# A change to a kernel

A Trainium2 kernel in Tile. Each change is traced through the code before it is run; then its result is given, and at the end why.

## The inputs

From the reference program:

~~~python
D_MODEL = 1024
BATCH = 1
SEQ = 1024
DEPTH = 2
N_A = DEPTH // 2
N_B = DEPTH - N_A
CHUNK = 128
D_GATE = D_MODEL
N_GROUPS = 8
GROUP_DIM = D_GATE // N_GROUPS
N_HEADS = 8
HEAD_DIM = 64
V_DIM = 2 * HEAD_DIM
QK_WIDTH = N_HEADS * 2 * HEAD_DIM
V_WIDTH = N_HEADS * V_DIM
Q_BLOCK = 128
D_FF = int(math.ceil(8 * D_MODEL / 3 / 256) * 256)
EPS = 1e-6
kernel_name = "yoco_gmlp_diffattn_alibi_swiglu"
_drawn_inputs = setup_inputs
def setup_inputs(seed: int = 0) -> dict:
    key = jax.random.key(seed)
    ks = jax.random.split(key, 20)
    f32 = jnp.float32
    def w(k, shape, fan_in):
        return jax.random.normal(k, shape, f32) * (fan_in ** -0.5)
    def gain(k, shape):
        return 1.0 + 0.05 * jax.random.normal(k, shape, f32)
    return {
        "x": jax.random.normal(ks[0], (BATCH, SEQ, D_MODEL), f32),
        "a_norm": gain(ks[1], (N_A, D_MODEL)),
        "a_w_in": w(ks[2], (N_A, D_MODEL, 2 * D_GATE), D_MODEL),
        "a_v_norm": gain(ks[3], (N_A, D_GATE)),
        "a_w_sp": w(ks[4], (N_A, N_GROUPS, CHUNK, CHUNK), CHUNK),
        "a_b_sp": 1.0 + 0.1 * jax.random.normal(ks[5], (N_A, N_GROUPS, CHUNK), f32),
        "a_w_out": w(ks[6], (N_A, D_GATE, D_MODEL), D_GATE),
        "ffn_norm": gain(ks[7], (DEPTH, D_MODEL)),
        "ffn_w_gu": w(ks[8], (DEPTH, D_MODEL, 2 * D_FF), D_MODEL),
        "ffn_w_down": w(ks[9], (DEPTH, D_FF, D_MODEL), D_FF),
        "kv_norm": gain(ks[10], (D_MODEL,)),
        "kv_w": w(ks[11], (D_MODEL, QK_WIDTH + V_WIDTH), D_MODEL),
        "b_norm": gain(ks[12], (N_B, D_MODEL)),
        "b_w_q": w(ks[13], (N_B, D_MODEL, QK_WIDTH), D_MODEL),
        "b_lambda": 0.1 * jax.random.normal(ks[14], (N_B, 4, HEAD_DIM), f32),
        "b_subln": gain(ks[15], (N_B, V_DIM)),
        "b_w_o": w(ks[16], (N_B, V_WIDTH, D_MODEL), V_WIDTH),
        "final_norm": gain(ks[17], (D_MODEL,)),
    }
def setup_inputs(seed=0):
    import zlib
    import numpy as np
    out = dict(_drawn_inputs(seed))
    spreads = {}
    factors = {'b_norm': 2.912}
    for name, (base, spread) in spreads.items():
        noise = np.random.default_rng([zlib.crc32(name.encode()), seed]).standard_normal(out[name].shape)
        drawn = base * np.exp(spread * noise) if base else spread * noise
        out[name] = __import__('jax').numpy.asarray(drawn.astype(out[name].dtype))
    for name, factor in factors.items():
        out[name] = (out[name] * factor).astype(out[name].dtype)
    return out
~~~

## The kernel

This version passes the check below. Parts that the changes do not touch are left out, as marked.

~~~python
import math
from contextlib import ExitStack, contextmanager
import concourse.bass as bass
import concourse.tile as tile
from concourse import mybir
from concourse.masks import make_identity
from concourse._compat import with_exitstack
F32 = mybir.dt.float32
F32R = mybir.dt.float32r
BF16 = mybir.dt.bfloat16
AF = mybir.ActivationFunctionType
ALU = mybir.AluOpType
PSUM = bass.MemoryType.PSUM
P = 128
D = 1024
S = 1024
KD = D // P
NT = S // P
# ... lines 19 to 26 left out
class Tensor:
# ... lines 28 to 33 left out
    def _keep(self, i):
        if self.kept is not None:
            self.kept.append(i.ins)
        return i
    @staticmethod
    def note(store, name, i):
        store.setdefault(name, []).append(i.ins)
    @contextmanager
    def keep(self, store, name):
        before = self.kept
# ... lines 44 to 47 left out
    def order(self, store, names):
        line = [i for n in names for i in store[n]]
        info = mybir.DependencyInfo(mybir.DependencyClass.NoSync, mybir.DependencyReason.DATA)
        for a, b in zip(line, line[1:]):
            self.tc.add_manual_dep(b, a.name, info, reason="order of issue")
@with_exitstack
def trunk(ctx, tc, out, x, a_norm, w_z, w_u, gv, w_spT, b_sp, w_out, ffn_norm, w_gu, w_down,
          kv_norm, w_k, w_v, b_norm, w_q, b_lambda, b_subln, w_o, final_norm):
    nc = tc.nc
    V, A, G = nc.vector, nc.scalar, nc.gpsimd
    T = Tensor(tc, nc.tensor)
    def pool(stack, name, bufs=1, **kw):
        return stack.enter_context(tc.tile_pool(name=name, bufs=bufs, reuse_waits="tile", **kw))
    def right(stack, name, bufs=1):
        return pool(stack, name, bufs, side="right")
    const = ctx.enter_context(tc.tile_pool(name="const", bufs=1))
# ... lines 64 to 70 left out
    mhalf = const.tile([P, 1], F32, name="mhalf")
    V.memset(mhalf, -0.5)
# ... lines 73 to 75 left out
    A.activation(junk[:, :1], mhalf, AF.Gelu_apprx_tanh)
# ... lines 77 to 91 left out
    def rstd_of(ss, scale, name):
# ... lines 93 to 95 left out
        G.tensor_tensor(r, m, mhalf, op=ALU.pow)
        return r
    HALF = (slice(0, 512), slice(512, 1024))
    marks = {}
    class Norm:
        def __init__(self, c, acc, sq):
            self.c, self.n, self.acc, self.sq, self.parts = c, c.stop - c.start, acc, sq, []
        def add(self, x, last=False):
            part = self.acc if not self.parts else self.sq()
            A.activation(part, x[:, self.c], AF.Square)
            if not self.parts or last == "part":
                self.parts.append(part)
            else:
                return (V if last else G).tensor_tensor(self.acc, self.acc, part, op=ALU.add)
        def finish(self, col, row, name=None):
            nt = self.n // P
            with T.keep(line, name and name + ("col",)):
                for j in range(nt):
                    for i, p in enumerate(self.parts):
                        T.matmul(col[:, j:j + 1], p[:, j * P:j * P + P], mean, start=i == 0, stop=i == len(self.parts) - 1)
            m = sm.tile([P, 4], F32, name="nm4")
            i = V.tensor_scalar(m[:, :nt], col[:, :nt], EPS, None, ALU.add)
# ... lines 118 to 124 stand in the diff
            return r
    def scale(x, c, row, gain=None):
        n = c.stop - c.start
        if gain is None:
            return V.tensor_tensor(x[:, c], x[:, c], row[:, :n], op=ALU.mult)
        return V.scalar_tensor_tensor(x[:, c], x[:, c], gain, row[:, :n], ALU.mult, ALU.mult)
    def split(hi, lo, src):
        A.copy(hi, src)
        return V.tensor_tensor(lo, src, hi.bitcast(F32), op=ALU.subtract)
    def new_hT(*pools):
        hi, lo = [], []
        for h in range(2):
            hp = pools[h % len(pools)]
            hi.append(hp.tile([P, KD, 512], F32R, name="hT_hi", tag="hT"))
            lo.append(hp.tile([P, KD, 512], F32R, name="hT_lo", tag="hT"))
        return hi, lo
    class Pieces:
        def __init__(self, raw_pool, raw_tag, w_pools, pattern):
            self.raw, self.raw_tag, self.w, self.pattern, self.n = raw_pool, raw_tag, w_pools, pattern, 0
        def __call__(self, ap, gain=None, raw=None, parts=1):
# ... lines 145 to 151 left out
            lo = p.tile([P, 1024], F32R, name="w_lo")
            if gain is None:
                for i in range(parts):
                    c = slice(i * 1024 // parts, (i + 1) * 1024 // parts)
                    split(hi[:, c], lo[:, c], raw[:, c])
            elif gain.shape[1] == 2:
                for k in range(2):
                    c = slice(k * 512, k * 512 + 512)
                    A.activation(hi[:, c], raw[:, c], AF.Copy, scale=gain[:, k:k + 1])
                    i = V.scalar_tensor_tensor(lo[:, c], raw[:, c], gain[:, k:k + 1], hi[:, c].bitcast(F32), ALU.mult, ALU.subtract)
                    T.note(line, ("vlo", self.n), i)
            else:
                v = raw.rearrange("p (k c) -> p k c", c=P)
                G.tensor_tensor(v, v, gain.unsqueeze(2).broadcast_to([P, KD, P]), op=ALU.mult)
                for i in range(parts):
                    c = slice(i * 1024 // parts, (i + 1) * 1024 // parts)
                    split(hi[:, c], lo[:, c], raw[:, c])
            return hi, lo
    def mm3(ps, terms, name=None):
# ... lines 171 to 176 left out
    line = {}
    def proj_rows(mmp, hT, get_piece, ncb, post, name, skip=0):
        hi, lo = hT
        for cb in range(ncb):
            ws = [get_piece(cb, kp) for kp in range(4)]
            for t in range(0 if cb else skip, NT):
# ... lines 183 to 185 left out
                for k in range(KD):
                    wh, wl = ws[k // 2]
                    cs = slice((k % 2) * 512, (k % 2) * 512 + 512)
                    terms.append(((hi[h][:, k, c], lo[h][:, k, c]), (wh[:, cs], wl[:, cs])))
                mm3(ps, terms, (name, cb, t))
                post(cb, t, ps)
    x_v = x.rearrange("(k p) s -> k p s", p=P)
    out_v = out.rearrange("(k p) s -> k p s", p=P)
    fgains = []
    xscr = [tc.dram_tile([NT, P, D], F32, name=f"xscr{i}") for i in range(4)]
    ascr = [tc.dram_tile([7, NF // 2, P, 512], F32, name=f"ascr{i}") for i in range(2)]
    vscr = tc.dram_tile([H, P, NT, 2 * P], F32R, name="vscr")
    oscr = tc.dram_tile([2, P, H, S], F32R, name="oscr")
# ... lines 199 to 207 stand in the diff
            hi, lo = {}, {}
            early_at = "T3" if layer else "T4"
            for n in ("B11", "B21", "T1", "T2", "B22", "T3", "T4"):
# ... lines 211 to 217 stand in the diff
                    A.copy(near, src)
                A.copy(hi[n][:, k], src)
                src = src if near is None else near
                T.note(line, ("lo", layer, n, k), V.tensor_tensor(lo[n][:, k], src, hi[n][:, k].bitcast(F32), op=ALU.subtract))
            h0, h1 = HALF
            def difference(name, to, a, b):
                T.note(line, ("d", layer) + name, (V if name == ("T2", 3) else G).tensor_tensor(to, a, b, op=ALU.subtract))
                return to
            sources = {
                "B11": lambda k: entry.scale(k, 0), "B21": lambda k: entry.scale(k + 4, 0), "B22": lambda k: entry.scale(k + 4, 1),
                "T1": lambda k: difference(("T1", k), xt[k][:, h0], entry.scale(k, 1), xt[k][:, h0]),
                "T2": lambda k: difference(("T2", k), xt[k][:, h0], xt[k + 4][:, h1], xt[k][:, h0]),
                "T3": lambda k: difference(("T3", k), xt[k][:, h1], xt[k + 4][:, h1], xt[k][:, h1]),
                "T4": lambda k: difference(("T4", k), xt[k][:, h0], xt[k + 4][:, h0], xt[k][:, h0])}
# ... lines 232 to 236 left out
            with tc.high_priority(offset=AHEAD):
                for n in ("B11", "B21", "B22", "T1", "T2"):
                    for k in range(4):
                        put(n, k, sources[n](k), stage() if n[0] == "T" else None)
            if layer:
                names = [("scale", 1, 0, k) for k in range(KD)] + [("lo", 1, n, k) for n in ("B11", "B21") for k in range(4)]
                for i, m in zip((3, 7, 11, 14, 17), range(3, KD)):
                    names.insert(i, ("sum", 1, 1, m))
                T.order(line, names)
            else:
                T.order(line, [("outlo", 2, 0), ("sum", 0, 0, 0), ("sum", 0, 0, 1), ("outlo", 2, 1), ("sum", 0, 0, 2), ("sum", 0, 0, 3), ("outlo", 2, 2)])
                wl = lambda i: ("outlo", 6, i)
                sc = lambda k: ("scale", 0, 0, k)
# ... lines 250 to 257 stand in the diff
                    T.note(line, name, split(w[:, 0], w[:, 1], src))
                    return w
                near = stage().rearrange("p (k c) -> p k c", c=P)[:, :src.shape[1]]
                A.copy(near, src)
                A.copy(w[:, 0], src)
                T.note(line, name, V.tensor_tensor(w[:, 1], near, w[:, 0].bitcast(F32), op=ALU.subtract))
                return w
            def multiply(ps, w, b, start, name):
                for k in range(4):
                    with T.keep(line, name + (k,)):
                        T.matmul(ps, w[:, 0, k], hi[b][:, k], start=start and k == 0, stop=False, skip_group_check=not start)
                        T.matmul(ps, w[:, 0, k], lo[b][:, k], start=False, stop=False, skip_group_check=not start)
                        T.matmul(ps, w[:, 1, k], hi[b][:, k], start=False, stop=k == 3, skip_group_check=not start)
# ... lines 271 to 274 left out
            def sums(j, gu):
                raw = (raw1 if n_raw[0] % 2 else raw0).tile([P, 2, 2, 4, P], F32, name="graw")
                n_raw[0] += 1
                nc.sync.dma_start(out=raw.rearrange("p a b k c -> p (a b k c)"), in_=w_gu[layer, j, gu])
                a11, a12, a21, a22 = raw[:, 0, 0], raw[:, 0, 1], raw[:, 1, 0], raw[:, 1, 1]
                s4, s3, s2, s1 = (sp.tile([P, 4, P], F32, name=n) if j or not gu else early[:, i]
                                  for i, n in enumerate(("S4", "S3", "S2", "S1")))
                T.note(line, ("S1", layer, j, gu), G.tensor_tensor(s1, a21, a22, op=ALU.add))
                T.note(line, ("S2", layer, j, gu), G.tensor_tensor(s2, s1, a11, op=ALU.subtract))
                T.note(line, ("S3", layer, j, gu), G.tensor_tensor(s3, a11, a21, op=ALU.subtract))
                return a11, a12, a22, s1, s2, s3, s4
            def sum4(j, gu, a12, s2, s4):
                T.note(line, ("S4", layer, j, gu), G.tensor_tensor(s4, a12, s2, op=ALU.subtract))
            def store(j, g, u, place=None):
                (G if j else V).tensor_tensor(g, g, u, op=ALU.mult)
                if place is not None:
                    nc.sync.dma_start(out=ascr[place, j], in_=g)
            def store_sums(j, a11, a12, a21, a22, room):
                s1, s2, s3, s4 = room
                for to, x, y, op_, place in ((s1, a12, a22, ALU.add, 1), (s2, s1, a11, ALU.subtract, 2), (s3, a11, a12, ALU.subtract, 4),
                                             (s4, a21, s2, ALU.subtract, 3)):
                    G.tensor_tensor(to, x, y, op=op_)
                    nc.sync.dma_start(out=ascr[place, j], in_=to)
            def unit(gu, res):
                def product(ps, src, b, start):
                    multiply(ps, weight(src, ("w", layer, 0, gu, b)), b, start, (layer, 0, gu, b))
                a11, a12, a22, s1, s2, s3, s4 = sums(0, gu)
                sum4(0, gu, a12, s2, s4)
                SRC[gu] = {"T3": s3, "T4": a22}
                Z, Y, X = (p.tile([P, 512], F32, name="mm") for p in mmp)
                product(X, a11, "B11", True)
                c11 = snap(f"c11{gu}", X, 2 - gu)
                yield
                product(Y, a12, "B21", True)
                T.note(line, ("c11", layer, 0, gu), V.tensor_tensor(c11, c11, Y, op=ALU.add))
                yield
                product(Y, s4, "B22", True)
                c12 = snap(f"c12{gu}", Y)
                yield
                product(Z, s1, "T1", True)
                c22 = snap(f"c22{gu}", Z)
# ... lines 316 to 324 stand in the diff
            SUMS, SRC = {}, {}
            def finer(n):
                src = [xt[k + (4 if n == "B21" else 0)][:, h0] for k in range(4)]
                halves = lambda t: t.rearrange("p (k c) -> p k c", k=2)
                names = iter(("c211", "c121", "c210", "c211"))
                f, o = {}, {}
                def room(i):
                    f[i] = halves(xt[i][:, h1] if n == "B21" else op.tile([P, 512], F32, name=next(names)))
                def total(i, x, y):
                    for k in range(2):
# ... lines 335 to 341 stand in the diff
                    room(i)
                total(0, lambda k: src[k][:, q1], lambda k: src[k][:, q0])
                total(2, lambda k: src[k + 2][:, q1], lambda k: src[k][:, q1])
                total(1, lambda k: src[k + 2][:, q1], lambda k: f[0][:, k])
                if n == "T4":
                    parts(0)
                room(3)
                total(3, lambda k: src[k + 2][:, q0], lambda k: f[1][:, k])
                for i in range(n == "T4", 4):
                    parts(i)
                q = lambda k, c: (hi[n][:, k, c], lo[n][:, k, c])
                SUMS[n] = {1: q(slice(0, 2), q0), 2: q(slice(2, 4), q0), 3: q(slice(2, 4), q1), 5: o[0], 6: o[1], 7: o[2], 4: o[3]}
            class Finer:
                def __init__(self, j, n, ag, au, ends):
# ... lines 356 to 359 left out
                    self.s1 = ps["s1"].tile([P, 2, P], F32, name="s1")
                    G.tensor_tensor(self.s1, a21, a22, op=ALU.add)
                    w = weight(ag, ("w", layer, j, n, 1))
                    self.w = {1: w[:, :, 0:2], 2: w[:, :, 2:4]}
                    G.tensor_tensor(a21, a11, a21, op=ALU.subtract)
                    G.tensor_tensor(a11, self.s1, a11, op=ALU.subtract)
                    G.tensor_tensor(a12, a12, a11, op=ALU.subtract)
                def weights(self, i):
                    if i == 5:
                        self.w[5] = weight(self.s1, ("w", layer, self.j, self.n, 5))
# ... lines 370 to 372 left out
                def mul(self, i):
                    ps, start = self.ps[i], i == 1 or i == 2 and self.n == "B21"
# ... lines 375 to 381 left out
            def pair(j):
                c0, c1 = slice(0, 256), slice(256, 512)
                A_ = [sums(j, gu) for gu in range(2)]
                Z, X = ([mmp[i].tile([P, 512], F32, name="mm") for _ in range(n)] for i, n in ((0, 1), (2, 2)))
                W = mmp[0].tile([P, 2, 256], F32, name="mm")
                Z.append(mmp[0].tile([P, 512], F32, name="mm"))
                def product(ps, src, b, gu, start):
                    multiply(ps, weight(src, ("w", layer, j, gu, b)), b, start, (layer, j, gu, b))
                def add(c, ps):
                    V.tensor_tensor(c, c, ps, op=ALU.add)
                (a11g, a12g, a22g, s1g, s2g, s3g, s4g), (a11u, a12u, a22u, s1u, s2u, s3u, s4u) = A_
                product(X[0], a11g, "B11", 0, True)
                c11g = snap("c110", X[0], 2)
                product(Z[0], s1g, "T1", 0, True)
                c22g = snap("c220", Z[0])
                sum4(j, 0, a12g, s2g, s4g)
                product(X[0], s2g, "T2", 0, False)
                c12g = snap("c120", X[0])
                product(X[1], a11u, "B11", 1, True)
                c11u = snap("c111", X[1])
                product(X[0], s3g, "T3", 0, False)
                add(c22g, X[0])
                product(Z[0], s4g, "B22", 0, False)
                add(c12g, Z[0])
                product(Z[1], s1u, "T1", 1, True)
                c22u = snap("c221", Z[1])
                sum4(j, 1, a12u, s2u, s4u)
# ... lines 409 to 414 stand in the diff
                fb = Finer(j, "T4", a22g, a22u, (X[0][:, c0], X[1][:, c0]))
                x = fb.mul(1)
                fb.mul(2)
                c21g = snap("c210", X[0])
                add(c21g[:, c0], x)
                product(X[1], s2u, "T2", 1, False)
                c12u = snap("c121", X[1])
                c21u = op.tile([P, 512], F32, name="c211")
                if j == 1:
                    names = [("d", layer, "T4", 3), ("f", layer, "B21")] + [(s, layer, 1, 0) for s in ("S1", "S2", "S3")]
                    T.order(line, names + [("S1", layer, 1, 1), ("S4", layer, 1, 0), ("f", layer, "T4")])
                for f, cg, cu in ((fa, c11g, c11u), (fb, c21g, c21u)):
# ... lines 427 to 438 left out
                product(X[1], s3u, "T3", 1, False)
                add(c22u, X[1])
                for f, cg, cu in ((fa, c11g, c11u), (fb, c21g, c21u)):
                    f.weights(7)
                    x = f.mul(7)
                    if f is fa:
                        both = cu.rearrange("p (i c) -> p i c", i=2)
                        V.tensor_tensor(both, both, x.unsqueeze(1).broadcast_to([P, 2, 256]), op=ALU.add)
# ... lines 447 to 456 left out
                product(Z[1], s4u, "B22", 1, False)
# ... lines 458 to 463 left out
            for b in ("B11", "B21", "B22", "T1", "T2"):
                for gu in range(2):
                    with tc.high_priority(offset=2 * AHEAD):
                        next(first[gu])
                    names += [(layer, 0, gu, b, k) for k in range(4)]
            for n, at in zip(("col", "row"), ((1, "B11", 0), (1, "B11", 2)) if layer else ((1, "B11", 1), (1, "B11", 3))):
                names.insert(names.index((layer, 0, *at)) + 1, (f"x{layer}", 1, n))
            T.order(line, names)
            for n in ("T3", "T4"):
                ws = [weight(SRC[gu][n], ("w", layer, 0, gu, n)) for gu in range(2)]
                if n == early_at:
                    hi[n] = ps[n].tile([P, 4, 512], F32R, name=n + "h", tag="early")
                for k in range(4):
                    put(n, k, sources[n](k), stage())
                for gu in range(2):
# ... lines 479 to 496 stand in the diff
            c21 = op.tile([P, 512], F32, name="c210")
            A.activation(c21, X, AF.Silu)
            store(0, c11, d11, 0)
            store(0, c22, d22, 6)
            store(0, c12, d12)
            store(0, c21, X1, 5)
            d21 = op.tile([P, 512], F32, name="c211")
            store_sums(0, c11, c12, c21, c22, (d22, d12, d11, d21))
            for j in range(1, NF // 2):
                pair(j)
    class Steps:
        def __init__(self, half, *parts):
# ... lines 509 to 524 left out
    def ffn_down(layer, ascr, xscr, ending):
        half = NF // 2
        with ExitStack() as st:
# ... lines 528 to 532 left out
            if layer:
# ... lines 534 to 536 left out
                w2_p, a0_p = home(pool, "w2"), home(pool, "a0")
# ... lines 538 to 540 left out
            else:
                w2_p, a0_p, w2b_p, a0b_p = (home(pool, n) for n in ("w2", "a0", "w2b", "a0b"))
# ... lines 543 to 548 left out
            W2 = Steps(half, (w2_p, "w2", 5), (w2b_p, "w2b", 6))
# ... lines 550 to 558 left out
            def split(p, src, name, o=None):
                o = p.tile([P, 2, 512], F32R, name="cut") if o is None else o
                A.copy(o[:, 0], src)
                T.note(line, name + ("lo",), V.tensor_tensor(o[:, 1], src, o[:, 0].bitcast(F32), op=ALU.subtract))
                return o
            def operands(acts, ws, name, keep=()):
                return [(split(ca_p, acts[i], name, *keep[2 * i:2 * i + 1]), split(cw_p, ws[i], name, *keep[2 * i + 1:2 * i + 2]))
                        for i in range(half)]
            def multiply(ps, ops, start, c=slice(0, 512), whole=None, name=None):
                n = len(ops)
                whole = n if whole is None else whole
                order = [(i, m) for i in range(whole) for m in range(4)] + [(i, m) for m in range(4) for i in range(whole, n)]
                for at, (i, m) in enumerate(order):
# ... lines 572 to 577 left out
            def product(ps, acts, ws, start, name, then=None, whole=None):
                name = ("product", layer, name)
                ops = operands(acts, ws, name)
                if then is not None:
                    to, x, y = then
                    for i in range(half):
                        s = V.tensor_tensor(to[i], x[i], y[i], op=ALU.subtract)
                        T.order({0: [line[name + ("lo",)][2 * i + 1], s.ins]}, [0])
                multiply(ps, ops, start, whole=whole, name=name)
            def add(ps, half, cb, c=slice(0, 512), after=None, name=None):
                for m in range(4):
                    d = xt[cb * 4 + m][:, half * 512 + c.start:half * 512 + c.stop]
                    i = V.tensor_tensor(d, d, ps[m][:, c], op=ALU.add)
                    if name:
                        T.note(line, ("add", layer, name, m), i)
                    if after:
                        after(cb * 4 + m)
# ... lines 595 to 602 left out
            with tc.issue_after(load(A0, act(2)).ins):
                xt = new_x(xscr)
            add(X, 0, 0)
            Z = four(psp[1])
# ... lines 607 to 616 left out
            note = lambda half, q=None: lambda k: end.add(half, k, q)
            add(Z, 0, 1, after=note(0), name=3)
            Y = four(psp[1])
            product(Y, A0, W4, True, 4, (W4, W4, W2))
            T.order({0: line["add", layer, 3, 0] + line["product", layer, 4, "lo"][2:3]}, [0])
            add(Y, 0, 0, after=note(0))
# ... lines 623 to 625 left out
            add(X, 1, 1, after=note(1), name=5)
            keep = []
            if layer:
                for p, name, n in ((w2_p, "w2", 2), (w2b_p, "w2b", 3), (a0_p, "a0", 2), (a0b_p, "a0b", 3), (w3_p, "w3", 5), (more_p, "more", 1)):
# ... lines 630 to 632 left out
            T.order({0: line["add", layer, 5, 0] + line["operands", layer, "lo"][2 + 2 * layer:3 + 2 * layer]}, [0])
# ... lines 634 to 638 left out
            for q, c in enumerate(end.cols):
                multiply(X, ops, False, c, 0 if q else half - 3, ("down", layer, q))
                add(X, 1, 0, c, note(1, q), ("last", q))
# ... lines 642 to 645 left out
            if layer:
                def adds(q):
                    x, a = ([(n, m) for m in range(4)] for n in (("add", 1, ("last", q)), ("acc", 1, q)))
# ... lines 649 to 651 left out
                for k in range(5, NT):
                    at = names.index(("gscale", 1, 0, k - 2))
                    names[at:at] = [("acc", 1, q, k) for q in range(2)]
                T.order(line, names)
                T.order(line, [("operands", 1, "lo")] + adds(0) + adds(1))
                first = line["dscale", 1]
                T.order({0: line["acc", 1, 1, 2] + first[:2] + line["down", 1, 2, "mean"] + first[2:] + line["dscale", 2]}, [0])
            return xt
    class Ending:
        def __init__(self, xt, pool, psum, place, layer, cols, spill=None, gain=None):
# ... lines 662 to 666 left out
            acc = pool.tile([P, 2, 512], F32, name="acc", tag="acc", bufs=1)
            sq = self.sq = lambda: pool.tile([P, 512], F32, name="sq", tag="sq")
            self.norms, self.rows = [Norm(HALF[0], acc[:, 0], sq)], {}
            for c in cols:
                self.norms.append(Norm(slice(512 + c.start, 512 + c.stop), acc[:, 1, c], lambda n=c.stop - c.start: sq()[:, :n]))
        def add(self, half, k, q=None):
            norms = self.norms[1:] if half else self.norms[:1]
            for j in range(len(norms)) if q is None else [q]:
                n = norms[j]
                if self.spill is not None:
                    marks["spill"] = nc.sync.dma_start(out=self.spill[k, :, n.c], in_=self.xt[k][:, n.c]).ins
                last = half and (k == 3 or len(self.cols) > 1 and k < 4)
                i = n.add(self.xt[k], "part" if k == 3 and q and q == len(self.cols) - 1 else last)
                if half and i:
                    T.note(line, ("acc", self.layer, j, k), i)
            if half == 0 and k == 3:
                marks["first"] = marks.get("spill")
        def finish(self, i):
            banks = (1, 2) if i == 1 and self.spill is None else (0, 3)
            cp, self.rows[i] = (self.psum[b].tile([P, 512], F32, name="dn", tag="d") for b in banks)
            self.norms[i].finish(cp, self.rows[i], ("down", self.layer, i))
        def pregain(self, i, ks):
            for k in ks:
                x = self.xt[k][:, self.norms[i].c]
                A.activation(x, x, AF.Copy, scale=self.gain[:, k:k + 1])
        def scale(self, i):
            c, row = self.norms[i].c, self.rows[i]
# ... lines 694 to 701 left out
            for k in range(NT):
                x = self.xt[k][:, c]
                to = x if y is None else y[:, k]
                if k in own:
                    T.note(line, ("gscale", self.layer, i, k), G.tensor_tensor(to, x, near[:, :n], op=ALU.mult))
                elif self.gain is None:
                    V.tensor_tensor(to, x, row[:, :n], op=ALU.mult)
                else:
                    T.note(line, ("dscale", i), V.scalar_tensor_tensor(to, x, self.gain[:, k:k + 1], row[:, :n], ALU.mult, ALU.mult))
                if self.spill is None:
                    if y is None:
                        nc.sync.dma_start(out=out_v[k, :, c], in_=to)
                    elif k % 2:
                        nc.sync.dma_start(out=out_v[k - 1:k + 1, :, c].rearrange("k p s -> p k s"), in_=y[:, k - 1:k + 1])
    class Entry:
        def __init__(self, layer, xt, norms, spill, col, row):
            self.layer, self.xt, self.norms, self.spill, self.col, self.row = layer, xt, norms, spill, col, row
            self.n, self.rows, self.names = [0, 0], {}, []
        def post(self, h, m, ps):
            x = self.xt[m]
# ... lines 722 to 730 stand in the diff
        def scale(self, k, h):
            T.note(line, ("scale", self.layer, h, k), scale(self.xt[k], HALF[h], self.rows[h], fgains[self.layer][:, k:k + 1]))
            return self.xt[k][:, HALF[h]]
    first = ExitStack()
    with ExitStack() as front:
        hp = [right(front, f"hT{h}", 2) for h in (1, 0)][::-1]
        rowp = pool(first, "row0", 2, space=PSUM)
        mmp = pool(front, "mm0", 4, space=PSUM)
        scp = pool(front, "sc0", 1, space=PSUM)
        hT = new_hT(*hp)
        zp = pool(front, "z", 2)
        gp = pool(front, "gmlp")
# ... lines 743 to 746 left out
        rawp = pool(front, "raw0", 3)
# ... lines 748 to 754 left out
        warm = scp.tile([P, 4, 2, P], F32, name="sc")
# ... lines 756 to 758 left out
        norms = [Norm(HALF[h], tp.tile([P, 512], F32, name=f"acc{h}", tag=("vh", "vl")[h]), sq) for h in range(2)]
        wz = []
        for k in range(KD):
            load_x(k, 0)
            if k == 0:
                ag = col(a_norm, KD, "ag")
# ... lines 765 to 767 left out
        for k in range(KD):
            norms[0].add(xt[k])
        rz, rrow = [], gp.tile([P, S], F32, name="rrow")
        def rows_of(h):
            c, r = (rowp.tile([P, 512], F32, name="row") for _ in range(2))
            rz.append(norms[h].finish(c, r))
            A.copy(rrow[:, HALF[h]], r)
        rows_of(0)
        for k in range(KD):
            load_x(k, 1)
            split_x(k, 1)
            norms[1].add(xt[k])
        bspb = bcast(gp, b_sp, "bspb")
        gvc = col(gv, KD, "gvc")
        fgains += [col(ffn_norm[layer], KD, f"fgain{layer}") for layer in range(2)]
        wsp_raw = rawp.tile([P, 1024], F32, name="raw")
        nc.sync.dma_start(out=wsp_raw, in_=w_spT)
        for g in range(H):
            gs = slice(g * P, g * P + P)
            G.affine_select(out=wsp_raw[:, gs], in_=wsp_raw[:, gs], pattern=[[1, P]],
                            compare_op=ALU.is_ge, fill=0.0, base=0, channel_multiplier=-1)
        sp = gp.tile([P, H, 2, P], F32R, name="sp")
        split(sp[:, :, 0], sp[:, :, 1], wsp_raw.rearrange("p (g c) -> p g c", c=P))
        z = [zp.tile([P, 4, D], F32, name="z") for _ in range(2)]
        def spatial(h):
            for g in range(H):
# ... lines 794 to 796 left out
                split(vh, vl, z[h][:, :, gs])
                ps = scp.tile([P, 4, 2, P], F32, name="sc")
# ... lines 799 to 801 left out
                V.scalar_tensor_tensor(z[h][:, :, gs], ps[:, :, 0], gvc[:, g:g + 1], bspb[:, gs].unsqueeze(1).broadcast_to([P, 4, P]),
# ... lines 803 to 819 left out
        for k in range(KD):
            wh, wl = wz[k // 2]
            cs = slice((k % 2) * 512, (k % 2) * 512 + 512)
            for t in range(4):
# ... lines 824 to 826 left out
                T.matmul(pss[t], hT[1][0][:, k, c], wh[:, cs], start=False, stop=k == KD - 1)
# ... lines 828 to 831 left out
        def both_halves(w, act, post):
            order = (4, 5, 6, 7, 0, 1, 2, 3)
            kept = {}
            for h in range(2):
                for n, m in enumerate(order if not h else (3, 2, 1, 0, 7, 6, 5, 4)):
# ... lines 837 to 840 left out
                    mm3(ps, [((wh[:, k * P:k * P + P], wl[:, k * P:k * P + P]), (act[0][h][:, k], act[1][h][:, k]))
                             for k in range(KD)])
                    post(h, m, ps)
        def post_u(h, g, ps):
# ... lines 845 to 848 left out
            G.tensor_tensor(z[h][:, :, gs], z[h][:, :, gs], u.rearrange("p (j c) -> p j c", c=P), op=ALU.mult)
        both_halves(w_u, hT, post_u)
        A.activation(junk[:, :1], z[1][:, 0, S - P:S - P + 1], AF.Silu)
# ... lines 852 to 857 left out
        norms = [Norm(HALF[h], tp.tile([P, 512], F32, name=f"acc{h}", tag=("vh", "vl")[h]), sq) for h in range(2)]
        tr = lambda h: rowp.tile([P, 512], F32, name="row")
        to_ffn = Entry(0, xt, norms, xscr[0], tr, tr)
# ... lines 861 to 865 left out
        def operands(name, left, right_):
            ops = []
            for i in range(4):
                o = [wp.tile([P, 2, 512], F32R, name=n) for n in ("w_hi", "w_lo")]
                for t, src in zip(o, (left[i], right_[i])):
                    T.note(line, ("outlo", name, i), split(tokens(t[:, 0]), tokens(t[:, 1]), src))
                ops.append(o)
            return ops
        def product(ps, ops, start, name, whole=4):
            order = [(i, m) for i in range(whole) for m in range(4)] + [(i, m) for m in range(4) for i in range(whole, 4)]
            for at, (i, m) in enumerate(order):
# ... lines 877 to 882 left out
        def four():
            s = scp.tile([P, 2, 512], F32, name="sc")
# ... lines 885 to 893 left out
        def combine(engine, to, x, y, op=ALU.subtract, after=None):
            for i in range(4):
                o = engine.tensor_tensor(to[i], x[i], y[i], op=op)
                if engine is G:
                    T.note(line, "outsum", o)
                if after is not None:
                    T.order({0: line["outlo", after, i][-1:] + [o.ins]}, [0])
        X = [mmp.tile([P, 512], F32, name="mm") for _ in range(4)]
# ... lines 902 to 904 left out
        Y = four()
        product(Y, ops, True, 1, 2)
        combine(G, b4, b[1], b[0])
        combine(G, a4, a[1], a[3], ALU.add)
        ops = operands(2, a4, b4)
        combine(G, a[1], a[0], a[1])
        whole(Y, 0, 0)
        Z = four()
        product(Z, ops, True, 2)
        combine(V, a[0], a4, a[0], after=2)
        combine(V, b[0], b[3], b4, after=2)
# ... lines 916 to 918 left out
        combine(G, a4, a[2], a[0])
        combine(G, b[1], b[3], b[1])
# ... lines 921 to 923 left out
        combine(G, b[3], b[2], b[0])
        T.order(line, ["outsum"])
# ... lines 926 to 935 left out
        for i, n in enumerate(("col", "row")):
            names.insert(names.index(("out", 5, 1 + i)) + 1, ("x0", 0, n))
# ... lines 938 to 943 left out
    with ExitStack() as mid:
        hp = (pool(mid, "hTa", 2), right(mid, "hTb", 2))
        wq_p = right(mid, "wqk", 4)
        kvg = col(kv_norm, KD, "kvg")
        bg = col(b_norm, KD, "bg")
        with ExitStack() as att:
# ... lines 950 to 953 left out
            with ExitStack() as st:
# ... lines 955 to 958 left out
                for h in range(2):
                    with tc.high_priority(offset=h * AHEAD // 2):
                        for k in range(KD):
                            split(xn[0][h][:, k], xn[1][h][:, k], xt[k][:, HALF[h]])
                def post_v(cb, t, ps):
                    vt = tp.tile([P, 4, 2, P], F32R, name="vt")
                    split(vt[:, :, 0], vt[:, :, 1], ps.rearrange("p (h c) -> p h c", c=P))
                    G.dma_start(out=vscr[cb * 4:cb * 4 + 4, :, t].rearrange("h p c -> p h c"), in_=vt.rearrange("p h a c -> p h (a c)"))
                def v_piece(cb, kp):
                    with tc.issue_after(marks["spill" if cb else "first"]):
# ... lines 969 to 975 left out
                T.order(line, steps + [("v", 0, 2, 0)])
                T.order({0: line["operands", 0, "lo"][4:22] + line["vlo", 3]}, [0])
# ... lines 978 to 984 left out
            G.dma_start(out=lam4[:, :256], in_=b_lambda.partition_broadcast(P))
# ... lines 986 to 997 left out
            def proj_stream():
                for h in range(H):
                    K = [kp_.tile([P, S], F32R, name=f"K{m}") for m in range(2)]
# ... lines 1001 to 1004 left out
                    for part in range(4):
# ... lines 1006 to 1009 left out
                        for k in range(KD):
# ... lines 1011 to 1013 left out
                            T.matmul(ps, wl[:, ks], xn[0][half][:, k], start=False, stop=(k == KD - 1))
                            if k < KD - 1:
                                yield
                        q = [qp.tile([P, 2, 512], F32R, name=f"Q{m}") for m in range(2)] if kind else None
                        for m in range(2):
# ... lines 1019 to 1022 left out
                            else:
                                A.activation(q[m][own, 0], ps[own], AF.Copy, scale=0.125)
                                V.scalar_tensor_tensor(q[m][own, 1], ps[own], 0.125, q[m][own, 0].bitcast(F32), ALU.mult, ALU.subtract)
                                if h < H - 1:
                                    G.dma_start(out=q[m][oth], in_=q[m][own])
# ... lines 1028 to 1034 left out
            def get_w(h, kind):
                if h < H and (h, kind) not in weights:
                    src, g = ((w_k, kvg), (w_q, bg))[kind]
                    with tc.issue_after(marks["spill"]):
                        weights[h, kind] = piece(src[h], g)
                return weights.get((h, kind))
# ... lines 1041 to 1043 left out
            def bias_of(h):
                if biases[h] is None:
                    bias = xs.tile([P, S], F32, name="bias", tag="xs")
                    if h == 0:
                        with tc.issue_after(marks["pow"]):
                            G.iota(bias, pattern=[[1, S]], base=P - S, channel_multiplier=-1, allow_small_or_imprecise_dtypes=True)
                        G.affine_select(out=bias[:, S - P:], in_=bias[:, S - P:], pattern=[[-1, P]], compare_op=ALU.is_ge,
                                        fill=-BIG, base=0, channel_multiplier=1)
                        G.tensor_scalar(bias, bias, 0.5, None, ALU.mult)
                    else:
                        G.tensor_scalar(bias, biases[h - 1], 0.5, None, ALU.mult)
                    biases[h] = bias
                return biases[h]
            class Block:
# ... lines 1058 to 1063 left out
                        Block.shared[h, self.half] = (op.tile([P, 4, P], F32, name="on"), sm.tile([P, 4], F32, name="s0"),
                                                      sm.tile([P, 4], F32, name="so"))
                    self.on4, self.s0, self.so = Block.shared[h, self.half]
                def scores(self, m):
# ... lines 1068 to 1077 left out
                    if m == 0:
                        self.s1 = sm.tile([P, 1], F32, name="s1", tag="s_s1")
                    acc = self.s1 if m else self.s0[:, qq:qq + 1]
                    if self.half:
                        Em = xs.tile([P, S], F32, name="E", tag="xs")
# ... lines 1083 to 1085 left out
                    for a, b in cuts:
                        n = max(b - a, 256)
                        ps = scp.tile([P, 512], F32, name="sc")
# ... lines 1089 to 1091 left out
                        V.tensor_tensor_reduce(out=Em[:, a:b], in0=ps[:, :b - a], in1=bias[:, S - L + a:S - L + b],
# ... lines 1093 to 1095 left out
                    A.activation(Em[:, :L], Em[:, :L], AF.Exp, scale=-1.0, bias=nm, accum_out=acc)
                    self.E[m] = Em
                def combine(self):
                    L, qq, E = self.L, self.qq, self.E
                    cc = sm.tile([P, 1], F32, name="cc", tag="s_cc")
                    V.reciprocal(self.s1, self.s1)
                    V.scalar_tensor_tensor(cc, self.s0[:, qq:qq + 1], nlam, self.s1, ALU.mult, ALU.mult)
# ... lines 1103 to 1130 left out
                def norm(self):
# ... lines 1132 to 1136 left out
                    G.tensor_tensor(r, e2, mhalf.broadcast_to([P, 4]), op=ALU.pow)
                    for qq in range(4):
                        A.activation(on4[:, qq], on4[:, qq], AF.Copy, scale=r[:, qq:qq + 1])
                def output(self, direct=None):
# ... lines 1141 to 1151 left out
                    if self.h < H - 1:
                        G.dma_start(out=oscr[0, :, self.h, hs], in_=oh)
                        G.dma_start(out=oscr[1, :, self.h, hs], in_=ol)
# ... lines 1155 to 1189 left out
            with tc.manual_schedule(engines=MANUAL):
# ... lines 1191 to 1200 left out
                for i, (h, qb) in enumerate(blocks):
                    if (h, qb) in ((H - 2, 2), (H - 2, 6)):
                        wo_a[0].append(piece(w_o[0, qb // 4]))
                    if (h, qb) == (H - 2, 5):
                        for n in range(2):
                            o_a.append(hp[0].tile([P, 4, S], F32R, name=f"oa{n}", tag="hT"))
                        for n in range(8):
                            G.dma_start(out=o_a[n % 2][:, n // 2], in_=oscr[n % 2, :, n // 2])
                    if (h, qb) == (H - 1, 0):
                        for n in range(2):
                            o_b.append(hp[1].tile([P, 4, S], F32R, name=f"ob{n}", tag="hT"))
                    if (h, qb) == (H - 1, 3):
                        for n in range(2):
                            G.dma_start(out=o_b[n][:, 0:3], in_=oscr[n, :, 4:7])
# ... lines 1215 to 1243 left out
            for h in range(2):
                for m in range(KD):
# ... lines 1246 to 1251 left out
            acc = qp.tile([P, 2, 512], F32, name="acc", tag="Q0")
            sq = lambda: qp.tile([P, 512], F32, name="sq", tag="Q1")
            norms = [Norm(HALF[h], acc[:, h], sq) for h in range(2)]
            to_ffn = Entry(1, xt, norms, xscr[3], lambda h: trp.tile([P, 512], F32, name="tr"),
                           lambda h: po_p.tile([P, 512], F32, name="po"))
            names = []
            for h in range(2):
                if h:
                    with T.keep(line, ("x1", "last")):
                        prev.output()
                    names.append(("x1", "last"))
                for m in range(KD):
# ... lines 1264 to 1278 left out
    fg = col(final_norm, KD, "fg")
    ffn_down(1, ascr[1], xscr[3], lambda *a: Ending(*a, 1, [slice(0, 256), slice(256, 512)], gain=fg))
def _layout(i):
# ... lines 1282 to 1285 left out
    def cols(w):
        n = w.shape[1] // P
        return w.reshape(KD, P, n, P).transpose(2, 1, 0, 3).reshape(n, P, 1024)
    a = {k: np.asarray(v) for k, v in i.items()}
    kv = a["kv_w"]
    r = {
        "x": a["x"][0].T, "a_norm": a["a_norm"][0].reshape(KD, P).T, "w_z": rows(a["a_w_in"][0][:, 1024:]),
        "w_u": cols(a["a_w_in"][0][:, :1024]), "gv": a["a_v_norm"][0].reshape(KD, P).T,
        "w_spT": a["a_w_sp"][0].transpose(2, 0, 1).reshape(P, 1024), "b_sp": a["a_b_sp"][0].reshape(1024),
        "w_out": a["a_w_out"][0].reshape(KD, P, 1024), "ffn_norm": a["ffn_norm"].reshape(2, KD, P).transpose(0, 2, 1),
        "w_gu": a["ffn_w_gu"].reshape(2, KD, P, 2, 2, NF // 2, P).transpose(0, 5, 3, 2, 4, 1, 6).reshape(2, NF // 2, 2, P, 2048),
        "w_down": a["ffn_w_down"].reshape(2, NF, P, 1024),
        "kv_norm": a["kv_norm"].reshape(KD, P).T, "w_k": cols(kv[:, :1024]), "w_v": rows(kv[:, 1024:]),
        "b_norm": a["b_norm"][0].reshape(KD, P).T, "w_q": cols(a["b_w_q"][0]),
        "b_lambda": a["b_lambda"][0].reshape(256), "b_subln": a["b_subln"][0].reshape(P, 1),
        "w_o": rows(a["b_w_o"][0]), "final_norm": a["final_norm"].reshape(KD, P).T,
    }
    return {k: np.ascontiguousarray(v) for k, v in r.items()}
def kernel(**inputs):
# ... lines 1305 to 1310 left out
    out = nc.dram_tensor("out_y", (D, S), F32, kind="ExternalOutput").ap()
# ... lines 1312 to 1314 left out
    return r.results[0]["out_y"].T.reshape(1, S, D)
~~~

## The check

Each version is built for the chip and then run in the instruction-level simulator with its race detector on. The run must end, and the outputs must be finite and agree with the reference within bounds. A version can fail by a data race, a semaphore race, a deadlock, NaN or inf, wrong values, a read of memory that it has not written, or a refusal by the build. The simulator fills memory that was never written with NaN and refuses most reads of bytes that still belong to an earlier tile. Tile gives a tile its slot at its first write; tiles of one tag take their slots in the order in which the code first writes them, while other ready work may be reordered; a deadlock over slots is found when the kernel is built. The race detector takes semaphore waits and drains, with what follows from them, as order. Queue order serves between TensorE's matmuls and transposes, except in the row-tile case below; on another engine it does not order a compute instruction's write after an earlier compute instruction's read, whatever the distance. It also counts as data races, when nothing orders them, two engines on one PSUM bank and 32-partition quadrant, reads included; two matmuls from different row tiles of one tiling mode into one bank and quadrant; and two Pool instructions in which different Q7 cores both read or both write the same 16 partitions, the cores being counted from each operand's start partition. A wait on an engine's compute instruction covers its earlier compute instructions. Most reads of SBUF or PSUM bytes last written under another tensor's name are refused, padding included.

## Change 1, to the kernel above

~~~diff
--- before.py
+++ after.py
@@ -118,7 +118,10 @@
             if name:
                 T.note(line, name + ("mean",), i)
             r = sm.tile([P, 4], F32, name="nr4")
-            marks["pow"] = G.tensor_tensor(r[:, :nt], m[:, :nt], mhalf.broadcast_to([P, nt]), op=ALU.pow).ins
+            i = G.tensor_tensor(r[:, :nt], m[:, :nt], mhalf.broadcast_to([P, nt]), op=ALU.pow)
+            marks["pow"] = i.ins
+            if name:
+                T.note(line, name + ("pow",), i)
             with T.keep(line, name and name + ("row",)):
                 for j in range(nt):
                     T.transpose(row[:, j * P:j * P + P], r[:, j:j + 1].broadcast_to([P, P]), ident)
@@ -199,9 +202,9 @@
     def ffn_up(entry, layer, ascr):
         with ExitStack() as st:
             xt = entry.xt
-            order = (("B11", "T1", "raw0", "raw1", "T2", "T3", "B22", "w1"), ("T4", "s", "B21", "S", "s1"))
+            order = (("B11", "T1", "raw0", "raw1", "T2", "T3", "B22", "w1"), ("T4", "S", "s", "B21", "s1"))
             if layer:
-                order = (("w1", "raw1", "raw0", "B11", "T1", "T2", "T3", "B21", "S"), ("T4", "s", "B22", "w2", "s1"))
+                order = (("w1", "raw1", "raw0", "B11", "T1", "T2", "T3", "B21", "S", "B21l"), ("T4", "s", "B22", "w2", "s1"))
             ps = {n: (pool, right)[side](st, f"g{n}{layer}", {"w1": 5 if layer else 6, "w2": 2}.get(n, 1)) for side in range(2) for n in order[side]}
             w1, op, sp, raw1, raw0 = (ps[n] for n in ("w1", "s", "S", "raw1", "raw0"))
             mmp = [pool(st, f"gmm{n}{layer}", 2, space=PSUM) for n in "ZYX"]
@@ -211,7 +214,7 @@
                 p = ps[n]
                 if n != early_at:
                     hi[n] = p.tile([P, 4, 512], F32R, name=n + "h")
-                lo[n] = p.tile([P, 4, 512], F32R, name=n + "l")
+                lo[n] = ps.get(n + "l", p).tile([P, 4, 512], F32R, name=n + "l")
             early = ps[early_at].tile([P, 4, 4, P], F32, name="early", tag="early")
             def put(n, k, src, near=None):
                 if near is not None:
@@ -250,8 +253,8 @@
                 sm_ = lambda m: ("sum", 0, 1, m)
                 b = lambda n, k: ("lo", 0, n, k)
                 T.order(line, [wl(0), wl(1), sm_(4), sm_(5), sc(0), sm_(6), sc(1), sm_(7), sc(2), sc(3), wl(2), wl(3), sc(4), sc(5),
-                               b("B11", 0), b("B11", 1), sm_(0), sc(6), b("B11", 2), sm_(1), sc(7), b("B11", 3), sm_(2),
-                               b("B21", 0), sm_(3), b("B21", 1), ("acc", 0, 1), b("B21", 2), b("B21", 3)])
+                               b("B11", 0), b("B11", 1), sm_(0), b("B11", 2), sm_(1), b("B11", 3), sm_(2), sm_(3), sc(6),
+                               ("acc", 0, 1, 7), b("B21", 0), ("acc", 0, 1, 8), b("B21", 1), sc(7), b("B21", 2), b("B21", 3)])
             def weight(src, name):
                 w = (ps["w2"] if layer and name[-1] == "B22" else w1).tile([P, 2, *src.shape[1:]], F32R, name="wg")
                 if name[1] == layer and name[2] == 0 and name[-1] not in ("T3", "T4"):
@@ -316,9 +319,9 @@
                 T.note(line, ("c12", layer, 0, gu), V.tensor_tensor(c12, c12, Z, op=ALU.add))
                 yield
                 product(X, s2, "T2", False)
-                V.tensor_tensor(c12, c12, X, op=ALU.add)
+                T.note(line, ("c12b", layer, 0, gu), V.tensor_tensor(c12, c12, X, op=ALU.add))
                 multiply(X, (yield), "T3", False, (layer, 0, gu, "T3"))
-                V.tensor_tensor(c22, c22, X, op=ALU.add)
+                T.note(line, ("c22", layer, 0, gu), V.tensor_tensor(c22, c22, X, op=ALU.add))
                 multiply(X, (yield), "T4", False, (layer, 0, gu, "T4"))
                 res += [c11, c12, X, c22]
                 yield
@@ -335,7 +338,7 @@
                         T.note(line, ("f", layer, n), G.tensor_tensor(f[i][:, k], x(k), y(k), op=ALU.subtract))
                 def parts(i):
                     t = xs.tile([P, 2, 2, 256], F32R, name="fine", tag="xs")
-                    split(t[:, 0], t[:, 1], f[i])
+                    T.note(line, ("fine", layer), split(t[:, 0], t[:, 1], f[i]))
                     o[i] = t[:, 0], t[:, 1]
                 q0, q1 = slice(0, 256), slice(256, 512)
                 for i in range(3):
@@ -409,6 +412,7 @@
                 if j == 1:
                     finer("B21")
                     finer("T4")
+                    T.order({0: line["c22", layer, 0, 1] + line["fine", layer]}, [0])
                 fa = Finer(j, "B21", a12g, a12u, (W[:, 0], W[:, 1]))
                 add(c11g[:, c0], fa.mul(1))
                 add(c11g[:, c0], fa.mul(2))
@@ -479,18 +483,23 @@
                     first[gu].send(ws[gu])
             sc, lo_, w = (lambda k: ("scale", layer, 1, k)), (lambda n, k: ("lo", layer, n, k)), (lambda n, gu: ("w", layer, 0, gu, n))
             c11_, c12_ = (lambda gu: ("c11", layer, 0, gu)), (lambda gu: ("c12", layer, 0, gu))
-            names = [w("B22", 0), w("B22", 1), sc(4), sc(5), lo_("B22", 0), sc(6), sc(7), lo_("B22", 1), sc(0), c11_(0), lo_("B22", 2), sc(1),
-                     lo_("B22", 3), c11_(1), sc(2), sc(3), w("T1", 0), lo_("T1", 0), lo_("T1", 1), w("T1", 1), lo_("T1", 2), lo_("T1", 3), w("T2", 0)]
-            names += [lo_("T2", k) for k in range(3)] + [("d", layer, "T2", 3), lo_("T2", 3), w("T2", 1), c12_(0), c12_(1)]
-            for n in ("T3", "T4"):
-                names += [w(n, 0), w(n, 1)] + [lo_(n, k) for k in range(4)]
+            names = [w("B22", 0), w("B22", 1), sc(4), sc(5), lo_("B22", 0), c11_(0), sc(6), lo_("B22", 1), sc(7), lo_("B22", 2), sc(0),
+                     lo_("B22", 3), sc(1), c11_(1), sc(2), sc(3), w("T1", 0), lo_("T1", 0), lo_("T1", 1), w("T1", 1), lo_("T1", 2), lo_("T1", 3), w("T2", 0),
+                     lo_("T2", 0), ("d", layer, "T2", 3), lo_("T2", 1), w("T2", 1), lo_("T2", 2), lo_("T2", 3), c12_(0), c12_(1), w("T3", 0), w("T3", 1),
+                     ("c12b", layer, 0, 0), lo_("T3", 0), lo_("T3", 1), ("c12b", layer, 0, 1), lo_("T3", 2), lo_("T3", 3), w("T4", 0), w("T4", 1),
+                     lo_("T4", 0), lo_("T4", 1), ("c22", layer, 0, 0), lo_("T4", 2), lo_("T4", 3), ("c22", layer, 0, 1)]
             T.order(line, names)
-            names = [("S4", layer, 0, 0)] + [(f"S{i}", layer, 0, 1) for i in (1, 2, 3, 4)]
+            g_, u_ = ([(f"S{i}", layer, 0, gu) for i in (1, 2, 3, 4)] for gu in range(2))
+            a_ = [("acc", layer, 1, i) for i in range(2, 7)]
+            if layer:
+                names = g_ + [a_[0], u_[0], a_[1], u_[1], a_[2], u_[3], a_[3], u_[2], a_[4]]
+            else:
+                names = [("x0", 0, "pow"), g_[0], g_[1], a_[0], g_[2], a_[1], a_[2], g_[3], u_[0], u_[1], u_[3], a_[3], a_[4], u_[2]]
             names += [("d", layer, "T1", k) for k in range(4)] + [("d", layer, "T2", k) for k in range(3)]
             names += [("d", layer, n, k) for n in ("T3", "T4") for k in range(4)]
             T.order(line, names)
             if not layer:
-                T.order({0: line["outsum"][:12] + line["S1", 0, 0, 0]}, [0])
+                T.order({0: line["outsum"][-1:] + line["x0", 0, "pow"]}, [0])
             (c11, c12, X, c22), (d11, d12, X1, d22) = g, u
             for c in (c11, c22, c12):
                 A.activation(c, c, AF.Silu)
@@ -722,9 +731,9 @@
             T.note(line, ("sum", self.layer, h, m), V.tensor_tensor(x[:, HALF[h]], x[:, HALF[h]], ps, op=ALU.add))
             nc.sync.dma_start(out=self.spill[m, :, HALF[h]], in_=x[:, HALF[h]])
             self.n[h] += 1
-            i = self.norms[h].add(x, last=self.n[h] == KD)
-            if self.n[h] == KD:
-                T.note(line, ("acc", self.layer, h), i)
+            i = self.norms[h].add(x, last=self.n[h] >= KD - h)
+            if i:
+                T.note(line, ("acc", self.layer, h, self.n[h]), i)
         def finish(self, h):
             self.rows[h] = self.row(h)
             self.norms[h].finish(self.col(h), self.rows[h], (f"x{self.layer}", h))
~~~

### Trace

1. The hunks in order.
 - `Norm.finish` notes the pow under `name + ("pow",)`.
 - `ffn_up` pool order: layer 0 moves "S"; layer 1 gains a one-buffer pool "B21l".
 - `lo[n]` takes `ps.get(n + "l", p)`.
 - The layer-0 Vector order now names `("acc", 0, 1, 7)` and `("acc", 0, 1, 8)`.
 - `unit` notes "c12b" and "c22".
 - `parts` notes ("fine", layer).
 - `pair(1)` orders c22 of unit 1 before "fine".
 - The long Vector list and the GpSimd list are rewritten, and the "outsum" order now leads to the pow.
 - `Entry.post`: `last=self.n[h] >= KD - h`, with notes under `("acc", self.layer, h, self.n[h])`.

2. Pow note. Is `i` an instruction that can be noted? `i = G.tensor_tensor(...)` is returned, `marks["pow"] = i.ins` keeps the old mark, and `T.note` appends `i.ins`. The earlier `i` was already noted as "mean". The operands are the same SBUF tiles on GpSimd, so no PSUM operand appears there. Closed.

3. Pools. In layer 1 the tile "B21l" [P, 4, 512] F32R, 8 KiB per partition, leaves pool "B21" for a pool of its own, so the sum on that side is unchanged. In layer 0, `ps.get("B21l", p)` falls back to `p`. No other `n + "l"` is a pool key: "B11l", "T1l", "B22l" and the rest do not occur. The name of the tile is still "B21l", and `put` still writes it before `multiply` reads it. Reordering "S" and "s" moves addresses. Closed.

4. Engine of the running sum. `post` increments `self.n[h]` first. For h = 1:
 - n = 1 appends the first part and returns None, so there is no note.
 - n = 2 to 6 have `last` False, so `(V if last else G)` gives GpSimd.
 - n = 7 and 8 give Vector.

 The names `a_` (2 to 6) are therefore GpSimd instructions and 7 and 8 are Vector, as the two lists need. For h = 0 only n = 8 is on Vector. `acc` and the parts are SBUF tiles and legal on both engines, and Tile tracks the handover of `acc` from GpSimd at n = 6 to Vector at n = 7. Closed.

5. Do the `ffn_up` names exist when used? "c12b" and "c22" are noted in `unit`, for each gu, before the yields that `first[gu].send` reaches. "fine" is noted inside `finer`, called just before its order line, and "c22" of layer 0 or 1 precedes `pair(1)`. `("x0", 0, "pow")` comes from finish(0) of the layer-0 Entry. Its order after the last "outsum" goes GpSimd to GpSimd; part of that code is left out. Nothing here shows a reversed pair.

6. GpSimd list in layer 1: S1 to S4 of gate 0, then acc n = 2, S1 of gate 1, acc 3, S2, acc 4, S4 of gate 1, acc 5, S3, acc 6. S2 reads S1 and S4 reads S2, which is consistent with the list. Layer 0 has S1, S2, S4, S3 for gate 1, also consistent. S3 reads only raw tiles. Closed.

7. New keys. Who else writes a four-part key beginning "acc"? `Ending.add` has `T.note(line, ("acc", self.layer, j, k), i)` for `half` and a returned instruction, with j the index of a norm and k the row tile. `line` is one dictionary for the whole kernel, and `T.note` is `store.setdefault(name, []).append(i.ins)`. Before the change, Entry's key was `("acc", self.layer, h)`, three parts, and could not meet it. Now Entry(1, ...) writes `("acc", 1, h, n)` for h = 0, 1 and n = 2 to 8, while the last Ending (`Ending(*a, 1, ...)`) writes `("acc", 1, j, k)` for j = 0, 1. These keys overlap at k = 2, 3, 5, 6, 7.

8. Does Ending really note k = 5? `add(X, 1, 1, after=note(1), name=5)` calls `end.add(1, k, None)` for k = 4, 5, 6, 7 over both norms. k = 4 fills `parts`; k = 5 runs `G.tensor_tensor` for each norm and is noted. So `line["acc", 1, 0, 5]` becomes [Entry h0 n5, Ending j0 k5] and `line["acc", 1, 1, 5]` becomes [Entry h1 n5, Ending j1 k5], Entry's first, because it was traced before the FFN.

9. Who orders those lists? At the end of `ffn_down(1)`: `names[at:at] = [("acc", 1, q, k) for q in range(2)]` for k from 5 to 7, then `T.order(line, names)`. `order` flattens the lists and makes each element wait on its predecessor through `add_manual_dep(b, a.name, ...)`. The two inserted names stand next to each other, so the flattened run for k = 5 is: Entry h0 n5, Ending j0 k5, Entry h1 n5, Ending j1 k5. The edge in the middle makes Entry h1 n5 wait for Ending j0 k5.

10. Can that edge be satisfied? Ending j0 k5 adds squares of `xt[5]` after the second FFN's products. Those use `ascr[1]`, made in `ffn_up(1)` from the residual scaled by Entry's rows. For h = 1, `scale` reads `rows[1]`, which `finish(1)` forms from Entry's `acc`, the sum that Entry h1 n5 writes. T2 and B22 operands use that scaled half, and the Ending's column half 512 to 1023 depends on it. So Ending j0 k5 depends on Entry h1 n5 by data, and Entry h1 n5 now depends on Ending j0 k5: a cycle. A NoSync edge carries no semaphore, yet it still orders issue, and neither instruction can be issued first.

11. Would the left-out lines 649 to 651 avoid it? The last of them builds the initial `names`; the inserted pairs and the call that orders them are printed, after them. The same fault recurs for k = 6 and 7. `line["acc", 1, 1, 2]` in the last order has Entry's instruction at the front, which alone would be harmless. Layer 0's lists are read in `ffn_up` before its Ending adds anything, so they stay clean.

12. Weighing. Pools, engines and `ffn_up` names hold. The key collision is met on every schedule, when the order is built: an instruction ahead of the second FFN must follow one at its end. The forecast is that instructions wait on each other for ever, found at build; a plainer refusal of the backward edge is less likely.

Verdict before the run: it deadlocks (chance of passing: 7 in 100).

### Result

The version deadlocked.

~~~text
DeadlockException: Deadlock detected!
Tile graw_14870 (needed by I-14871, InstDMACopy from kernel.py::281) is waiting for a slot of tag 'graw' (without tag= or offset=, a tile's tag is its name) of pool 'graw11' (bufs=1); all of that tag's slots are held by graw_14569.
Tile graw_14861 (needed by I-14862, InstDMACopy from kernel.py::281) is waiting for a slot of tag 'graw' (without tag= or offset=, a tile's tag is its name) of pool 'graw01' (bufs=1); all of that tag's slots are held by graw_14539.
Tile sq_14124 (needed by I-14125, InstActivation from kernel.py::105) is waiting for a slot of tag 'Q1' of pool 'q' (bufs=2); all of that tag's slots are held by sq_14088, sq_14106.
If the tiles on a line above must be live at the same time, raise bufs= for their tag or give some of them another tag.
  line 1321, in kernel: with tile.TileContext(nc, schedule_with_timeline_sim=True) as tc:
~~~

## Trying a fix

Steps 7 to 10 found it. sq_14124 waits because blocked Entry sums keep sq_14088 and sq_14106, the two Q1 buffers; graw_14861 and graw_14870 wait behind graw_14539 and graw_14569, whose readers likely follow those sums. Entry's notes need their own key, leaving Ending's orders intact.

~~~diff
--- before.py
+++ after.py
@@ -255,5 +255,5 @@
                 T.order(line, [wl(0), wl(1), sm_(4), sm_(5), sc(0), sm_(6), sc(1), sm_(7), sc(2), sc(3), wl(2), wl(3), sc(4), sc(5),
                                b("B11", 0), b("B11", 1), sm_(0), b("B11", 2), sm_(1), b("B11", 3), sm_(2), sm_(3), sc(6),
-                               ("acc", 0, 1, 7), b("B21", 0), ("acc", 0, 1, 8), b("B21", 1), sc(7), b("B21", 2), b("B21", 3)])
+                               ("eacc", 0, 1, 7), b("B21", 0), ("eacc", 0, 1, 8), b("B21", 1), sc(7), b("B21", 2), b("B21", 3)])
             def weight(src, name):
                 w = (ps["w2"] if layer and name[-1] == "B22" else w1).tile([P, 2, *src.shape[1:]], F32R, name="wg")
@@ -491,5 +491,5 @@
             T.order(line, names)
             g_, u_ = ([(f"S{i}", layer, 0, gu) for i in (1, 2, 3, 4)] for gu in range(2))
-            a_ = [("acc", layer, 1, i) for i in range(2, 7)]
+            a_ = [("eacc", layer, 1, i) for i in range(2, 7)]
             if layer:
                 names = g_ + [a_[0], u_[0], a_[1], u_[1], a_[2], u_[3], a_[3], u_[2], a_[4]]
@@ -734,5 +734,5 @@
             i = self.norms[h].add(x, last=self.n[h] >= KD - h)
             if i:
-                T.note(line, ("acc", self.layer, h, self.n[h]), i)
+                T.note(line, ("eacc", self.layer, h, self.n[h]), i)
         def finish(self, h):
             self.rows[h] = self.row(h)
~~~

Entry and Ending no longer share a list, so no order at the end of the second FFN can hold back a sum of attention's Entry. All three printed uses follow the new key, and unchanged left-out lines cannot name the four-part notes that the change introduced. No tile or engine changes. The remaining risk is a second wait that the first hid: the layer-1 GpSimd list places S1 to S4 of gate 0 ahead of the sums, and pool addresses are partly unseen. Chance of passing: 85 in 100.

The patched version passed the check.

The pass confirms that a key of its own for Entry's sums ends the deadlock, though the patched version was not run on a chip. The patch cures the fault for the check and gives up no hunk or overlap of the change. No hunk was tested alone. The forecast's "unchanged left-out lines cannot name the four-part notes" is too strong: the unchanged printed `("acc", 1, q, k)` named them by accident, and the left-out lines were guessed at.

## Why change 1 failed

`line` is one dictionary for the whole kernel, and `T.order` flattens every list under a key. Two writers of one key therefore enter one order, in the sequence in which they were traced. This rule comes from the code of `note` and `order`. Before the change Entry's three-part `("acc", self.layer, h)` kept its instruction apart from the four-part key of `Ending.add`.

On a chip. The build stops while the instructions are being ordered, so no program exists and nothing reaches a chip.

The trace in hindsight. The trace's forecast was right, by the real cause. Steps 7 to 10 decided it.

Step 7 needs one correction in "These keys overlap at k = 2, 3, 5, 6, 7" for j = 0, 1. For j = 1, k = 3 the call passes "part" and `add` returns None, so nothing is noted; j = 1 overlaps at 2, 5, 6, 7 only.

The patched version passes with the other hunks unchanged, which settles the doubts of steps 2 to 6 for the simulator, with all of them in place together.

To carry over. When a change adds a key to a dictionary shared by several classes, search every `T.note` for a key of the same shape, and follow each `T.order` that flattens it, since a merged list can order an early instruction after a late one.
